# A change to a kernel

A Trainium2 kernel in Tile for eight cores. Each change is traced through the code before it is run; then its result is given, and at the end why.

## The inputs

From the reference program:

~~~python
D_MODEL = 1024
BATCH = 1
SEQ = 2048
DEPTH = 1
CHUNK = 64
QBLK = 128
MIX_WIDTH = D_MODEL
DIFF_QK_DIM = 64
DIFF_V_DIM = 2 * DIFF_QK_DIM
DIFF_HEADS = (MIX_WIDTH // 2) // DIFF_V_DIM
SB_DIM = 64
SB_HEADS = (MIX_WIDTH // 2) // SB_DIM
NUM_BUCKETS = 32
MAX_DISTANCE = 128
D_FF = ((8 * D_MODEL + 3 * 256 - 1) // (3 * 256)) * 256
EPS = 1e-6
DIFF_Q_COLS = DIFF_HEADS * 2 * DIFF_QK_DIM
DIFF_V_COLS = DIFF_HEADS * DIFF_V_DIM
SB_COLS = SB_HEADS * SB_DIM
IN_COLS = 2 * DIFF_Q_COLS + DIFF_V_COLS + 3 * SB_COLS
SPLIT_POINTS = (DIFF_Q_COLS, 2 * DIFF_Q_COLS, 2 * DIFF_Q_COLS + DIFF_V_COLS,
                2 * DIFF_Q_COLS + DIFF_V_COLS + SB_COLS,
                2 * DIFF_Q_COLS + DIFF_V_COLS + 2 * SB_COLS)
kernel_name = "hymba_diffattn_stickbreaking_block"
_drawn_inputs = setup_float32
def setup_float32(seed: int = 0) -> dict:
    key = jax.random.key(0)
    ks = jax.random.split(key, 20)
    f32 = jnp.float32
    def gain(k, shape):
        return 1.0 + 0.05 * jax.random.normal(k, shape, f32)
    return {
        "x": jax.random.normal(ks[0], (BATCH, SEQ, D_MODEL), f32),
        "norm1_w": gain(ks[1], (DEPTH, D_MODEL)),
        "w_in": jax.random.normal(ks[2], (DEPTH, D_MODEL, IN_COLS), f32) * D_MODEL ** -0.5,
        "q_norm_w": gain(ks[3], (DEPTH, DIFF_QK_DIM)),
        "k_norm_w": gain(ks[4], (DEPTH, DIFF_QK_DIM)),
        "lambda_q1": 0.1 * jax.random.normal(ks[5], (DEPTH, DIFF_QK_DIM), f32),
        "lambda_k1": 0.1 * jax.random.normal(ks[6], (DEPTH, DIFF_QK_DIM), f32),
        "lambda_q2": 0.1 * jax.random.normal(ks[7], (DEPTH, DIFF_QK_DIM), f32),
        "lambda_k2": 0.1 * jax.random.normal(ks[8], (DEPTH, DIFF_QK_DIM), f32),
        "diff_out_norm_w": gain(ks[9], (DEPTH, DIFF_V_DIM)),
        "sb_out_norm_w": gain(ks[10], (DEPTH, SB_DIM)),
        "w_out": jax.random.normal(ks[11], (DEPTH, MIX_WIDTH, D_MODEL), f32) * MIX_WIDTH ** -0.5,
        "norm2_w": gain(ks[12], (DEPTH, D_MODEL)),
        "w_gate": jax.random.normal(ks[13], (DEPTH, D_MODEL, D_FF), f32) * D_MODEL ** -0.5,
        "w_up": jax.random.normal(ks[14], (DEPTH, D_MODEL, D_FF), f32) * D_MODEL ** -0.5,
        "w_down": jax.random.normal(ks[15], (DEPTH, D_FF, D_MODEL), f32) * D_FF ** -0.5,
        "rel_bias": 0.5 * jax.random.normal(ks[16], (NUM_BUCKETS, DIFF_HEADS), f32),
    }
def setup_float32(seed=0):
    import zlib
    import numpy as np
    out = dict(_drawn_inputs(seed))
    spreads = {}
    factors = {'lambda_q1': 8.0, 'lambda_k2': 3.289}
    for name, (base, spread) in spreads.items():
        noise = np.random.default_rng([zlib.crc32(name.encode()), seed]).standard_normal(out[name].shape)
        drawn = base * np.exp(spread * noise) if base else spread * noise
        out[name] = __import__('jax').numpy.asarray(drawn.astype(out[name].dtype))
    for name, factor in factors.items():
        out[name] = (out[name] * factor).astype(out[name].dtype)
    return out
def setup_inputs():
    return {k: jnp.asarray(v).astype(jnp.bfloat16) for k, v in setup_float32(0).items()}
~~~

## The kernel

This version passes the check below. Parts that the changes do not touch are left out, as marked.

~~~python
import numpy as np
import concourse.bass as bass
import concourse.tile as tile
from concourse import mybir
from concourse.kernels.custom_comms.mesh import (
    tile_mesh_allgather_device,
    tile_mesh_alltoall_device,
)
AF = mybir.ActivationFunctionType
ALU = mybir.AluOpType
AX = mybir.AxisListType
BF = mybir.dt.bfloat16
F32 = mybir.dt.float32
GROUPS = [list(range(8))]
EPS = 1e-6
NEG = -30000.0
DEBUG = True
def input_shard_spec():
    return {"rel_bias": (None, ("core_a", "core_b"))}
def _bucket(rel):
    nb, max_exact, max_distance = 16, 8, 128
    ret = (rel > 0).astype(np.int64) * nb
    n = np.abs(rel)
    nf = np.maximum(n, 1).astype(np.float32)
    large = max_exact + (
        np.log(nf / np.float32(max_exact))
        / np.float32(np.log(max_distance / max_exact))
        * np.float32(nb - max_exact)
    ).astype(np.int64)
    large = np.minimum(large, nb - 1)
    return ret + np.where(n < max_exact, n, large)
def _constants():
    import ml_dtypes
    bf = ml_dtypes.bfloat16
    ident = np.eye(128, dtype=np.float32)
    rev = ident[:, ::-1]
    p = np.arange(128)
    k = 127 - np.arange(128)
    sbmask = np.where(k[None, :] >= p[:, None], NEG, 0.0)
    cst = np.concatenate([ident, rev, sbmask], axis=1).astype(bf)
    s = np.arange(384)
    onehot = (_bucket(127 - s)[None, :] == np.arange(32)[:, None]).astype(bf)
    comp = np.repeat((np.arange(8) % 2)[:, None], 128, axis=1).astype(np.float32)
    return cst, onehot, comp
class Plan:
    ENGINES = ("PE", "ACT", "DVE", "POOL", "SP", "NONE")
    def __init__(self, slots, t0=0.0):
        self.slots = {k: [t0] * n for k, n in slots.items()}
        self.tasks = []
        self.t0 = t0
        self.holders = {}
    def add(self, eng, cost, fn, deps=(), prio=0.0, acq=(), rel=(), lat=0.0, after=0.0):
        t = {
            "eng": eng, "cost": cost, "fn": fn, "deps": [d for d in deps if d is not None],
            "prio": (prio, len(self.tasks)), "acq": acq, "rel": rel, "lat": lat, "after": after,
            "end": None,
        }
        self.tasks.append(t)
        return t
    def run(self):
        free = {e: self.t0 for e in self.ENGINES}
        pending = list(self.tasks)
        users = {}
        for t in self.tasks:
# ... lines 65 to 68 left out
        while pending:
            best = None
            for e in self.ENGINES:
                cands = []
                for t in pending:
                    if t["eng"] != e or any(d["end"] is None for d in t["deps"]):
                        continue
                    r = max(free[e], t["after"])
                    for d in t["deps"]:
                        same = d["eng"] == e
                        gap = 0.0 if same and e == "PE" else (0.07 if same else 0.2)
                        r = max(r, d["end"] + d["lat"] + gap)
                    ok = True
                    for pool, _ in t["acq"]:
                        if not self.slots[pool]:
                            ok = False
                            break
                        r = max(r, min(self.slots[pool]))
                    if ok:
                        cands.append((r, t))
                if not cands:
                    continue
                te = min(c[0] for c in cands)
                near = [c for c in cands if c[0] <= te + 0.04]
                c = min(near, key=lambda c: c[1]["prio"])
                if best is None or c[0] < best[0]:
                    best = (c[0], c[1], e)
            if best is None:
                for t in pending[:400]:
                    if all(d["end"] is not None for d in t["deps"]):
                        print("STUCK", t["eng"], t["fn"].__qualname__[-60:], t["prio"], t["acq"])
                print("STUCK", self.slots)
            assert best is not None, "no schedulable task"
            start, t, e = best
            for pool, key in t["acq"]:
                s = self.slots[pool]
                s.remove(min(s))
            t["end"] = start + t["cost"]
            if e != "NONE":
                free[e] = t["end"]
            for r in t["rel"]:
                users[r] -= 1
                last[r] = max(last.get(r, 0.0), t["end"])
                if users[r] == 0:
                    self.slots[r[0]].append(last[r] + 0.2)
# ... lines 114 to 118 left out
    def report(self):
        import collections
        nb = int(max(t["end"] for t in self.order) / 10) + 1
        for e in self.ENGINES[:4]:
            h = [0.0] * nb
# ... lines 124 to 128 left out
        for t in self.order:
            n = t["fn"].__qualname__.split("kernel.<locals>.")[-1].split(".")[0] if t["fn"] else "gate"
            a = g.setdefault((n, t["prio"][0]), [1e9, 0])
            a[0] = min(a[0], t["end"] - t["cost"]); a[1] = max(a[1], t["end"])
        for k, v in g.items():
            print("PLAN", k, round(v[0], 1), round(v[1], 1))
def kernel(tc, ins, outs):
# ... lines 136 to 145 left out
    wvec_d = nc.dram_tensor("k_wvec", [1, 384], BF)
    from contextlib import ExitStack
    with ExitStack() as es:
        const = es.enter_context(tc.sbuf_pool(name="const", bufs=1))
        wpool = es.enter_context(tc.sbuf_pool(name="weights", bufs=1))
        pj_cm = tc.sbuf_pool(name="proj", bufs=1, side="right")
        pj = pj_cm.__enter__()
        attn_cm = tc.sbuf_pool(name="attn", bufs=1)
        work_cm = tc.sbuf_pool(name="work", bufs=3)
        small = es.enter_context(tc.sbuf_pool(name="small", bufs=4))
        attn = attn_cm.__enter__()
        work = work_cm.__enter__()
        ps_s = es.enter_context(tc.psum_pool(name="ps_s", bufs=4))
        ps_pd = es.enter_context(tc.psum_pool(name="ps_pd", bufs=1))
        ps_ps = es.enter_context(tc.psum_pool(name="ps_ps", bufs=1))
        ps_d = es.enter_context(tc.psum_pool(name="ps_d", bufs=2))
        xres = [const.tile([128, 1024], BF, name=f"x{h}") for h in range(2)]
        def load_x(h):
            nc.sync.dma_start(
                out=xres[h][:], in_=x[0, bass.ds(pid * 128 + h * 1024, 128), :]
            )
        ET = mybir.EngineType
        ENG = {ET.PE, ET.Activation, ET.DVE, ET.Pool, ET.SP}
# ... lines 169 to 171 left out
        mhalf = const.tile([128, 16], F32, name="mhalf")
        nc.vector.memset(mhalf[:], -0.5)
        warm = const.tile([128, 1], F32, name="warm")
        nc.scalar.activation(warm[:], mhalf[:, 0:1], AF.Tanh)
        cst = const.tile([128, 384], BF, name="cst")
        nc.scalar.dma_start(out=cst[:], in_=cst_d[:, :])
        ident, rev, sbmask = (cst[:, k * 128 : (k + 1) * 128] for k in range(3))
        w1t = pj.tile([128, 8], BF, name="w1t")
        nc.scalar.dma_start(out=w1t[:], in_=ins["norm1_w"][0, :].rearrange("(c p) -> p c", p=128))
        revf = pj.tile([128, 128], F32, name="revf")
        nc.scalar.dma_start(out=revf[:], in_=revf_d[:, :])
        win = pj.tile([128, 8, 448], BF, name="win")
        hd = pid // 2
# ... lines 185 to 192 left out
        ):
            nc.sync.dma_start(
                out=win[:, :, dst : dst + width], in_=wv[:, :, bass.ds(src, width)]
            )
        load_x(1)
        relb = const.tile([32, 1], BF, name="relb")
        nc.sync.dma_start(out=relb[:], in_=ins["rel_bias"][:, :])
        oneh = pj.tile([32, 384], BF, name="oneh")
        nc.sync.dma_start(out=oneh[:], in_=onehot_d[:, :])
        qkw = const.tile([64, 2], BF, name="qkw")
        nc.sync.dma_start(out=qkw[:, 0:1], in_=ins["q_norm_w"][0, :].unsqueeze(1))
        nc.sync.dma_start(out=qkw[:, 1:2], in_=ins["k_norm_w"][0, :].unsqueeze(1))
        lamv = const.tile([128, 4, 64], BF, name="lamv")
        for n, nm in enumerate(("lambda_q1", "lambda_k1", "lambda_q2", "lambda_k2")):
            nc.sync.dma_start(out=lamv[:, n, :], in_=ins[nm][0:1, :].to_broadcast([128, 64]))
        comp = const.tile([128, 1], F32, name="comp")
        nc.sync.dma_start(out=comp[:], in_=comp_d[bass.ds(pid, 1), :].rearrange("o p -> p o"))
        b15 = const.tile([128, 1], BF, name="b15")
        nc.sync.dma_start(out=b15[:], in_=ins["rel_bias"][15:16, :].to_broadcast([128, 1]))
        wsb = const.tile([128, 64], BF, name="wsb")
        nc.sync.dma_start(out=wsb[:], in_=ins["sb_out_norm_w"][0:1, :].to_broadcast([128, 64]))
        wdo = const.tile([128, 128], BF, name="wdo")
        nc.sync.dma_start(out=wdo[:], in_=ins["diff_out_norm_w"][0:1, :].to_broadcast([128, 128]))
        def scale_win(eng, dst, width):
            eng.tensor_tensor(
                out=win[:, :, dst : dst + width], in0=win[:, :, dst : dst + width],
                in1=w1t[:].unsqueeze(2).to_broadcast([128, 8, width]), op=ALU.mult,
            )
        qtd = attn.tile([128, 16, 128], BF, name="qtd")
        qts = attn.tile([128, 16, 128], BF, name="qts")
        ktd = attn.tile([128, 16, 128], BF, name="ktd")
        kt = attn.tile([128, 16, 128], BF, name="kt")
        vt = attn.tile([128, 16, 194], BF, name="vt")
        send = [attn.tile([128, 8, 192], BF, name=f"send{h}") for h in range(2)]
        NF = 3
        fac = [attn.tile([128, 514], F32, name=f"fac{n}") for n in range(NF)]
        nc.vector.memset(qtd[64:128, :, :], 0.0)
        nc.vector.memset(qts[0:64, :, :], 0.0)
        nc.gpsimd.memset(ktd[64:128, :, :], 1.0)
        nc.vector.memset(vt[:, :, 192:193], 1.0)
        for n in range(NF):
            nc.vector.memset(fac[n][:, 0:1], 1.0)
        ones1 = pj.tile([1, 1], F32, name="ones1")
        nc.vector.memset(ones1[:], 1.0)
        pieces = ((0, 0, 4), (0, 4, 8), (1, 0, 8))
        uT = [pj.tile([128, 8, (b - a) * 128], BF, name=f"uT{n}") for n, (h, a, b) in enumerate(pieces)]
        ssall = [pj.tile([1, 8, 128], F32, name=f"ssall{h}") for h in range(2)]
        rcol = const.tile([128, 16], F32, name="rcol")
        ecol = const.tile([128, 16], F32, name="ecol")
        with tc.collective(
            replica_groups=GROUPS, shared_outs=[t[:] for t in uT + ssall], sems=5
        ) as cc:
            def flip(half):
                pt = ps_s.tile([128, 8, 128], BF, name="s")
                for c in range(8):
                    nc.tensor.transpose(
                        pt[:, c, :], xres[half][:, c * 128 : (c + 1) * 128], rev
                    )
                return pt
            def cast(n, mine):
                cc.remote_dma_broadcast_einops(
                    uT[n][:], mine[:].rearrange("p c t -> p (c t)"),
                    remote_sem=cc.sems[n], repeat="R p f -> S p R f",
                )
            def square(half):
                sqj = pj.tile([128, 1024], BF, name="sqj")
                ss = small.tile([128, 1], F32, name="ss1")
                nc.scalar.activation(sqj[:], xres[half][:], AF.Square, accum_out=ss[:])
                return ss
            def row(half, ss):
                prow = ps_d.tile([128, 512], F32, name="pd")
                nc.tensor.matmul(prow[0:1, 0:128], lhsT=ss[:], rhs=revf[:], start=True, stop=True)
                srow = pj.tile([1, 128], F32, name="srow", bufs=2)
                nc.vector.tensor_copy(srow[:], prow[0:1, 0:128])
                cc.remote_dma_broadcast_einops(
                    ssall[half][:], srow[:], remote_sem=cc.sems[3 + half],
                    repeat="R p f -> S p R f",
                )
            mines = [
                pj.tile([128, c1 - c0, 128], BF, name=f"mine{n}")
                for n, (h, c0, c1) in enumerate(pieces)
            ]
            pt = flip(0)
            nc.vector.tensor_copy(mines[0][:], pt[:, 0:4, :])
            nc.scalar.copy(mines[1][:], pt[:, 4:8, :])
            cast(0, mines[0])
            cast(1, mines[1])
            scale_win(nc.vector, 0, 64)
            scale_win(nc.gpsimd, 64, 64)
            scale_win(nc.vector, 128, 64)
            ss = square(0)
            row(0, ss)
            scale_win(nc.gpsimd, 192, 64)
            scale_win(nc.vector, 256, 64)
            scale_win(nc.vector, 320, 128)
            pt = flip(1)
            nc.vector.tensor_copy(mines[2][:, 0:4, :], pt[:, 0:4, :])
            nc.scalar.copy(mines[2][:, 4:8, :], pt[:, 4:8, :])
            cast(2, mines[2])
            ss = square(1)
            row(1, ss)
            for n in range(3):
                cc.wait_inc(cc.sems[n], 16, acquire=[uT[n][:]])
            for half in range(2):
                cc.wait_inc(cc.sems[3 + half], 16, acquire=[ssall[half][:]])
        qkf = const.tile([64, 2], F32, name="qkf")
        wqk = const.tile([64, 1], F32, name="wqk")
        lprod = const.tile([128, 2, 64], F32, name="lprod")
        lsum = const.tile([128, 2], F32, name="lsum")
        lexp = const.tile([128, 2], F32, name="lexp")
        lam1 = const.tile([128, 1], F32, name="lam1")
        coef = const.tile([128, 1], F32, name="coef")
        wdf = const.tile([128, 128], F32, name="wdf")
        wrow = pj.tile([1, 384], BF, name="wrow")
        tb = const.tile([128, 256], BF, name="tb")
        b15f = const.tile([128, 1], F32, name="b15f")
        K = {}
        def k_wqk():
            nc.vector.tensor_copy(qkf[:], qkw[:])
            nc.vector.tensor_scalar(
                out=wqk[:], in0=qkf[:, 0:1], scalar1=qkf[:, 1:2], scalar2=0.125,
                op0=ALU.mult, op1=ALU.mult,
            )
        def k_lam():
            lv = lamv[:].rearrange("p (g t) d -> p g t d", t=2)
            nc.vector.tensor_mul(lprod[:], lv[:, :, 0, :], lv[:, :, 1, :])
            nc.vector.tensor_reduce(out=lsum[:], in_=lprod[:], axis=AX.X, op=ALU.add)
        def k_exp():
            nc.scalar.activation(lexp[:], lsum[:], AF.Exp)
        def k_coef():
            nc.vector.tensor_scalar(
                out=lam1[:], in0=lexp[:, 0:1], scalar1=lexp[:, 1:2], scalar2=1.0 + (0.8 - 0.6),
                op0=ALU.subtract, op1=ALU.add,
            )
            nc.vector.tensor_scalar(
                out=coef[:], in0=lam1[:], scalar1=comp[:], scalar2=-1.0,
                op0=ALU.mult, op1=ALU.mult,
            )
            nc.vector.tensor_scalar(
                out=coef[:], in0=coef[:], scalar1=1.0, scalar2=None, op0=ALU.add
            )
            nc.vector.tensor_scalar(
                out=wdf[:], in0=wdo[:], scalar1=1.0 - (0.8 - 0.6), scalar2=None, op0=ALU.mult
            )
            nc.vector.tensor_copy(b15f[:], b15[:])
        def k_bias():
            K["pw"] = ps_s.tile([128, 512], F32, name="s")
            nc.tensor.matmul(
                K["pw"][0:1, 0:384], lhsT=relb[:], rhs=oneh[:], start=True, stop=True
            )
        def k_row():
            nc.vector.tensor_copy(wrow[:], K["pw"][0:1, 0:384])
        def k_hankel():
            nc.sync.dma_start(out=wvec_d[:, :], in_=wrow[:])
            wap = wvec_d[:, :]
            hank = bass.AP(tensor=wap.tensor, offset=wap.offset, ap=[[1, 128], [1, 256]])
            nc.sync.dma_start(out=tb[:], in_=hank)
        def k_mask():
            nc.vector.memset(tb[0:64, 0:64], NEG)
        RS = {}
        def row_sums(half):
            pc = RS[half] = ps_s.tile([128, 512], F32, name="s")
            for m in range(8):
                nc.tensor.matmul(
                    pc[:, m : m + 1],
                    lhsT=ssall[half][0:1, m, :],
                    rhs=ones1[:], start=True, stop=True,
                )
        def row_ms(half):
            sl = slice(half * 8, half * 8 + 8)
            pc = RS[half]
            ms = RS[half, "m"] = small.tile([128, 8], F32, name="ms_x")
            nc.vector.tensor_scalar(
                out=ms[:], in0=pc[:, 0:8], scalar1=1.0 / 1024, scalar2=EPS,
                op0=ALU.mult, op1=ALU.add,
            )
            nc.vector.tensor_scalar(
                out=ecol[:, sl], in0=ms[:], scalar1=EPS, scalar2=None, op0=ALU.mult
            )
        def row_pow(half):
            sl = slice(half * 8, half * 8 + 8)
            nc.gpsimd.tensor_tensor(
                out=rcol[:, sl], in0=RS[half, "m"][:], in1=mhalf[:, 0:8], op=ALU.pow
            )
        wg = wpool.tile([128, 8, 2816], BF, name="wg")
        wu = wpool.tile([128, 8, 2816], BF, name="wu")
        landed = const.tile([128, 1], BF, name="landed")
        def k_mark():
            K["mark"] = nc.gpsimd.tensor_copy(landed[:], uT[2][:, 7, 1023:1024])
        def k_weights():
            wgv = ins["w_gate"][0].rearrange("(c p) f -> p c f", p=128)
            wuv = ins["w_up"][0].rearrange("(c p) f -> p c f", p=128)
            for q in range(4):
                sl = slice(q * 704, (q + 1) * 704)
                for dst, src in ((wg, wgv), (wu, wuv)):
                    dma = nc.sync.dma_start(out=dst[:, :, sl], in_=src[:, :, sl])
                    tc.add_manual_dep(
                        dma.ins, K["mark"].ins.name,
                        mybir.DependencyInfo(
                            mybir.DependencyClass.Sync, mybir.DependencyReason.DATA
                        ),
                        reason="bulk weights after the gather",
                    )
        head.__exit__(None, None, None)
        pl = Plan(
            {"s": 4, "po": 1, "pv": 1, "pd": 2, "fac": NF, "pb": 3, "a": 3, "at": 3, "e": 3,
             "qkn": 3, "tt": 2, "o": 2, "obd": 2},
            t0=0.0,
        )
        add = pl.add
        def pe(n):
            return n / 1950.0
        def act(n, extra=0.0):
            return n / 1200.0 + 0.06 + extra
        def rms(ss_task, ss, n, width, tag, prio, box, key, eps=EPS):
            def ms():
                t = small.tile([128, width], F32, name="ms_" + tag)
                nc.vector.tensor_scalar(
                    out=t[:], in0=box[ss][:], scalar1=1.0 / n, scalar2=eps,
                    op0=ALU.mult, op1=ALU.add,
                )
                box[key + "m"] = t
            def pw():
                r = small.tile([128, width], F32, name="rs_" + tag)
                nc.gpsimd.tensor_tensor(
                    out=r[:], in0=box[key + "m"][:], in1=mhalf[:, 0:width], op=ALU.pow
                )
                box[key] = r
            a = add("DVE", 0.07, ms, [ss_task], prio)
            return add("POOL", 0.6, pw, [a], prio)
        kready, qready, vready, dready, pj_last = {}, {}, {}, {}, []
        def project(b, prio):
            half, blk = divmod(b, 8)
            if half == 0:
                uv = [uT[c // 4][:, blk, (c % 4) * 128 : (c % 4) * 128 + 128] for c in range(8)]
            else:
                uv = [uT[2][:, blk, c * 128 : c * 128 + 128] for c in range(8)]
            B = {}
            pool, tag = (ps_s, "s") if b in (2, 3) else (ps_d, "pd")
            key = (tag, f"proj{b}")
            def mm(c0):
                def f():
                    if c0 == 0:
                        B["pp"] = pool.tile([128, 512], F32, name=tag)
                    for c in range(c0, c0 + 2):
                        nc.tensor.matmul(
                            B["pp"][:, 0:448], lhsT=uv[c], rhs=win[:, c, :],
                            start=(c == 0), stop=(c == 7),
                        )
                return f
            m = None
            for c0 in (0, 2, 4, 6):
                m = add("PE", pe(896), mm(c0), [m], -2.5 if b < 4 and c0 < 4 else prio,
                        acq=[key] if c0 == 0 else (),
                        after=9.0 if half else (3.0 if c0 > 2 else 0.0))
            def qk():
                return B["pp"][:, 0:256].rearrange("p (g e d) -> p g e d", g=2, e=2)
            def f_sq():
                B["sq"] = small.tile([128, 2, 64], F32, name="sqqk", bufs=2)
                nc.scalar.activation(B["sq"][:], qk()[:, :, 0, :], AF.Square)
            def f_ss():
                B["ss"] = small.tile([128, 2], F32, name="ssqk")
                nc.vector.tensor_reduce(out=B["ss"][:], in_=B["sq"][:], axis=AX.X, op=ALU.add)
            def f_cp():
                B["qkn"] = work.tile([128, 2, 2, 64], BF, name="qkn")
                nc.scalar.activation(
                    B["qkn"][:, :, 1, :], qk()[:, :, 1, :], AF.Copy, scale=rcol[:, b : b + 1]
                )
            def f_v():
                nc.scalar.activation(
                    vt[:, b, 0:192], B["pp"][:, 256:448], AF.Copy, scale=rcol[:, b : b + 1]
                )
            def f_qkn():
                nc.vector.tensor_tensor(
                    out=B["qkn"][:, :, 0, :], in0=qk()[:, :, 0, :],
                    in1=B["r"][:].unsqueeze(2).to_broadcast([128, 2, 64]), op=ALU.mult,
                )
            sq = add("ACT", 0.16, f_sq, [m], prio)
            cp = add("ACT", 0.25, f_cp, [m, rs_task[b // 8]], prio, acq=[("qkn", b)], rel=[key])
            ss = add("DVE", 0.2, f_ss, [sq], prio)
            vready[b] = add("ACT", 0.31, f_v, [m, rs_task[b // 8]], prio, rel=[key])
            r = rms(ss, "ss", 64, 2, "qk", prio, B, "r", ecol[:, b : b + 1])
            qn = add("DVE", 0.2, f_qkn, [r, cp], prio, rel=[key])
            ks = ("s", f"pt{b}")
            def f_t():
                B["pt"] = ps_s.tile([128, 8, 128], BF, name="s")
                nc.tensor.transpose(B["pt"][:, 0, :], B["qkn"][:, 0].rearrange("p e d -> p (e d)"), rev)
                nc.tensor.transpose(B["pt"][:, 1, :], B["qkn"][:, 1].rearrange("p e d -> p (e d)"), ident)
            tr = add("PE", 0.22, f_t, [qn], prio, acq=[ks], rel=[("qkn", b)])
            def f_qd():
                nc.vector.tensor_scalar(
                    out=qtd[0:64, b, :], in0=B["pt"][0:64, 0, :], scalar1=wqk[:], scalar2=None,
                    op0=ALU.mult,
                )
            def f_qs():
                nc.scalar.copy(qts[64:128, b, :], B["pt"][64:128, 0, :])
            def f_k():
                nc.scalar.copy(kt[:, 15 - b, :], B["pt"][:, 1, :])
            def f_kd():
                nc.gpsimd.tensor_copy(ktd[0:64, 15 - b, :], kt[0:64, 15 - b, :])
            qd = add("DVE", 0.19, f_qd, [tr, k1], prio, rel=[ks])
            qs = add("ACT", 0.16, f_qs, [tr], prio, rel=[ks])
            k = add("ACT", 0.16, f_k, [tr], prio, rel=[ks])
            kd = add("POOL", 0.2, f_kd, [k], prio)
            qready[b], kready[b], dready[b] = qs, k, [qd, kd]
            pj_last.append(tr)
        nfac, chain = [0], {}
        sent = {}
        def stick(i, prio):
            half, blk = divmod(i, 8)
            n = i + 1
            B = {}
            prev_scan, prev_key, prev_pv = None, None, None
            for c0 in range(0, n, 4):
                cw = min(4, n - c0)
                prev_scan, prev_key, prev_pv = stick_chunk(
                    i, n, c0, cw, prio, B, prev_scan, prev_key, prev_pv
                )
            def f_sq():
                B["sqo"] = small.tile([128, 64], F32, name="sqo", bufs=2)
                B["sso"] = small.tile([128, 1], F32, name="sso")
                nc.scalar.activation(B["sqo"][:], B["po"][:], AF.Square, accum_out=B["sso"][:])
            def f_cp():
                B["ob"] = small.tile([128, 64], F32, name="ob", bufs=2)
                nc.scalar.copy(B["ob"][:], B["po"][:])
            def f_send():
                nc.vector.scalar_tensor_tensor(
                    out=send[half][:, blk, 128:192], in0=B["ob"][:], scalar=B["r"][:],
                    in1=wsb[:], op0=ALU.mult, op1=ALU.mult,
                )
            sq = add("ACT", 0.2, f_sq, [prev_pv], -3.0, rel=[("po", i)])
            cp = add("ACT", 0.11, f_cp, [prev_pv], -3.0, rel=[("po", i)])
            r = rms(sq, "sso", 64, 1, "so", prio, B, "r")
            sent["s", i] = add("DVE", 0.15, f_send, [r, cp], prio)
        def stick_chunk(i, n, c0, cw, prio, B, prev_scan, prev_key, prev_pv):
            w = cw * 128
            kb = 15 - i + c0
            C = {}
# ... lines 531 to 537 left out
            def f_z():
                z = C["z"] = ps_s.tile([128, 512], F32, name="s")
# ... lines 540 to 554 left out
            def f_th():
                nc.scalar.activation(fb[:, 1 : 1 + w], C["z"][:, 0:w], AF.Tanh, scale=-0.0625)
            def f_f():
                nc.gpsimd.tensor_scalar(
                    out=fb[:, 1 : 1 + w], in0=fb[:, 1 : 1 + w], scalar1=0.5, scalar2=0.5,
                    op0=ALU.mult, op1=ALU.add,
                )
            def f_scan():
                pb = work.tile([128, 514], F32, name="pb")
                init = 1.0 if first else B["pb"][:, 512:513]
                nc.vector.tensor_tensor_scan(
                    out=pb[:, 0 : 1 + w], data0=fb[:, 0 : 1 + w], data1=fb[:, 0 : 1 + w],
                    initial=init, op0=ALU.mult, op1=ALU.bypass,
                )
                B["pb"] = C["pb"] = pb
            def f_sub():
                a = C["a"] = work.tile([128, 512], BF, name="a")
                pb = C["pb"]
                nc.vector.tensor_tensor(
                    out=a[:, 0:w], in0=pb[:, 0:w], in1=pb[:, 1 : 1 + w], op=ALU.subtract
                )
            def f_t():
                pt = C["pt"] = ps_s.tile([128, 8, 128], BF, name="s")
                for t in range(cw):
                    nc.tensor.transpose(pt[:, t, :], C["a"][:, t * 128 : (t + 1) * 128], ident)
            def f_at():
                C["at"] = work.tile([128, 4, 128], BF, name="at")
                nc.scalar.copy(C["at"][:, 0:cw, :], C["pt"][:, 0:cw, :])
            def f_pv():
                if first:
                    B["po"] = ps_ps.tile([128, 64], F32, name="po")
                for t in range(cw):
                    j = i - c0 - t
                    nc.tensor.matmul(
                        B["po"][:], lhsT=C["at"][:, t, :], rhs=vt[:, j, 0:64],
                        start=(first and t == 0), stop=(lastc and t == cw - 1),
                    )
# ... lines 592 to 608 left out
        def diff(i, prio, gate):
            half, blk = divmod(i, 8)
            n = i + 1
            B = {}
            chunks = [[i, i - 1] if i else [i]]
            far = list(range(i - 2, -1, -1))
            chunks += [far[m : m + 4] for m in range(0, len(far), 4)]
            done, pv = 0, None
            for ci, blks in enumerate(chunks):
                pv = diff_chunk(i, n, ci, blks, done, B, prio, pv, gate)
                done += len(blks)
            def f_ob():
                B["ob"] = small.tile([128, 129], F32, name="obd", bufs=2)
                nc.scalar.copy(B["ob"][:], B["pv"][:])
            def f_rl():
                rl = B["rl"] = small.tile([128, 1], F32, name="rl")
                nc.vector.reciprocal(rl[:], B["ob"][:, 128:129])
            def f_send():
                nc.vector.tensor_scalar(
                    out=send[half][:, blk, 0:128], in0=B["ob"][:, 0:128], scalar1=B["rl"][:],
                    scalar2=coef[:], op0=ALU.mult, op1=ALU.mult,
                )
            t = add("ACT", 0.17, f_ob, [pv], -3.0, rel=[("pv", i)], acq=[("obd", i)])
            t = add("DVE", 0.08, f_rl, [t], -3.0)
            sent["d", i] = add("DVE", 0.2, f_send, [t], -3.0, rel=[("obd", i)])
        def diff_chunk(i, n, ci, blks, done, B, prio, prev_pv, gate):
            w = len(blks) * 128
            C = {}
            sk, ek = ("s", f"l{i}_{ci}"), ("e", f"e{i}_{ci}")
            def f_l():
                s = C["s"] = ps_s.tile([128, 512], F32, name="s")
                if ci == 0:
                    nc.tensor.matmul(s[:, 0:w], lhsT=ident, rhs=tb[:, 0:w], start=True, stop=False)
                for t, j in enumerate(blks):
                    nc.tensor.matmul(
                        s[:, t * 128 : (t + 1) * 128], lhsT=ktd[:, 15 - j, :], rhs=qtd[:, i, :],
                        start=(ci > 0), stop=(ci > 0 or t == len(blks) - 1),
                    )
            def f_e():
                e = C["e"] = work.tile([128, 4, 128], BF, name="e")
                ev = e[:].rearrange("p a b -> p (a b)")
                if ci == 0:
                    nc.scalar.activation(ev[:, 0:w], C["s"][:, 0:w], AF.Exp)
                else:
                    nc.scalar.activation(ev[:, 0:w], C["s"][:, 0:w], AF.Exp, bias=b15f[:])
            def f_pv():
                if ci == 0:
                    B["pv"] = ps_pd.tile([128, 129], F32, name="pv")
                for t, j in enumerate(blks):
                    nc.tensor.matmul(
                        B["pv"][:], lhsT=C["e"][:, t, :], rhs=vt[:, j, 64:193],
                        start=(done + t == 0), stop=(done + t == n - 1),
                    )
# ... lines 662 to 670 left out
        L = {}
        h1, hT, u2, htask, hdone = [None] * 2, [None] * 2, [None] * 2, [None] * 2, [[], []]
        def mix(half, prio, arrive):
            B = {}
            def f_yd():
                rv = recv[half]
                yd = B["yd"] = wdp.tile([128, 4, 128], F32, name="yd")
                rr = rv[:, :, 0:128].rearrange("p (h c) d -> p h c d", c=2)
                nc.vector.tensor_add(yd[:], rr[:, :, 0, :], rr[:, :, 1, :])
            def f_sq():
                B["ss"] = small.tile([128, 4], F32, name="yss")
                for h in range(4):
                    sq = small.tile([128, 128], BF, name="ysq", bufs=2)
                    nc.scalar.activation(
                        sq[:], B["yd"][:, h, :], AF.Square, accum_out=B["ss"][:, h : h + 1]
                    )
            def f_msb():
                B["mx"] = wdp.tile([128, 1024], BF, name="mix")
                nc.gpsimd.tensor_copy(
                    B["mx"][:, 512:1024].rearrange("p (r d) -> p r d", r=8),
                    recv[half][:, :, 128:192],
                )
            def f_mh(h):
                def f():
                    nc.vector.scalar_tensor_tensor(
                        out=B["mx"][:, h * 128 : (h + 1) * 128], in0=B["yd"][:, h, :],
                        scalar=B["r"][:, h : h + 1], in1=wdf[:], op0=ALU.mult, op1=ALU.mult,
                    )
                return f
# ... lines 700 to 704 left out
            def f_t(src, key):
                def f():
                    B[key] = ps_d.tile([128, 8, 128], BF, name="pd")
                    for c in range(8):
                        nc.tensor.transpose(
                            B[key][:, c, :], B[src][:, c * 128 : (c + 1) * 128], ident
                        )
                return f
            def f_ev(key, dst, name):
                def f():
                    B[dst] = wdp.tile([128, 8, 128], BF, name=name, bufs=2 if name == "u2" else 1)
                    nc.vector.tensor_copy(B[dst][:], B[key][:])
                return f
# ... lines 718 to 721 left out
            def f_mm(d, c0):
                def f():
                    if c0 == 0:
                        B["pp", d] = ps_d.tile([128, 512], F32, name="pd")
                    for c in range(c0, c0 + 2):
                        nc.tensor.matmul(
                            B["pp", d][:], lhsT=B["mixT"][:, c, :],
                            rhs=L["wo"][:, c, d * 512 : (d + 1) * 512],
                            start=(c == 0), stop=(c == 7),
                        )
                return f
            def f_h(d):
                def f():
                    if d == 0:
                        h1[half] = wdp.tile([128, 1024], F32, name=f"h{half}")
                    nc.vector.tensor_add(
                        h1[half][:, d * 512 : (d + 1) * 512], B["pp", d][:],
                        xres[half][:, d * 512 : (d + 1) * 512],
                    )
                return f
            for d in range(2):
                kd = ("pd", f"wo{half}{d}")
                m = None
                for c0 in (0, 2, 4, 6):
                    m = add("PE", pe(1024), f_mm(d, c0), [ev, m, L["wo_task"]], prio,
                            acq=[kd] if c0 == 0 else ())
                hd_.append(add("DVE", 0.6, f_h(d), [m] + hd_, prio, rel=[kd]))
            def f_sq2():
                B["u"] = wdp.tile([128, 1024], BF, name="mix")
                B["ss2"] = small.tile([128, 1], F32, name="ss1")
                nc.scalar.activation(B["u"][:], h1[half][:], AF.Square, accum_out=B["ss2"][:])
            def f_u():
                nc.vector.scalar_tensor_tensor(
                    out=B["u"][:], in0=h1[half][:], scalar=B["r2"][:], in1=L["w2b"][:],
                    op0=ALU.mult, op1=ALU.mult,
                )
            s2 = add("ACT", 1.03, f_sq2, hd_, prio)
            r2 = rms(s2, "ss2", 1024, 1, "n1", prio, B, "r2")
            uu = add("DVE", 1.2, f_u, [r2], prio)
            k2 = ("pd", f"ut{half}")
            tr2 = add("PE", 0.84, f_t("u", "pt2"), [uu], prio, acq=[k2])
            def f_u2():
                f_ev("pt2", "u2T", "u2")()
                u2[half] = B["u2T"]
                hT[half] = wdp.tile([128, 22, 128], BF, name=f"hT{half}")
            htask[half] = add("DVE", 0.6, f_u2, [tr2], prio, rel=[k2])
        def gateup(half, fg, prio):
            B = {}
            kp = ("pd", f"gu{half}_{fg}")
            def f_mm(q):
                k, t = (0, 0, 2, 2)[q], q % 2
                wt = wg if k == 0 else wu
                def f():
                    if q == 0:
                        B["pp"] = ps_d.tile([128, 4, 128], F32, name="pd")
                    fi = fg * 2 + t
                    for c in range(8):
                        nc.tensor.matmul(
                            B["pp"][:, k + t, :], lhsT=wt[:, c, fi * 128 : (fi + 1) * 128],
                            rhs=u2[half][:, c, :], start=(c == 0), stop=(c == 7),
                        )
                return f
            m = [None]
            for q in range(4):
                m.append(add("PE", pe(1024), f_mm(q), [htask[half], m[-1]], prio,
                             acq=[kp] if q == 0 else ()))
            def f_tt():
                B["tt"] = wdp.tile([128, 2, 128], F32, name="tt", bufs=2)
                nc.scalar.activation(B["tt"][:], B["pp"][:, 0:2, :], AF.Tanh, scale=0.5)
            def f_gg():
                B["gg"] = B["tt"]
                nc.vector.scalar_tensor_tensor(
                    out=B["gg"][:], in0=B["tt"][:], scalar=1.0, in1=B["pp"][:, 0:2, :],
                    op0=ALU.add, op1=ALU.mult,
                )
            def f_h():
                nc.vector.tensor_mul(
                    hT[half][:, fg * 2 : fg * 2 + 2, :], B["gg"][:], B["pp"][:, 2:4, :]
                )
            tt = add("ACT", act(256), f_tt, [m[4]], prio, acq=[("tt", (half, fg))])
            gg = add("DVE", 0.34, f_gg, [tt], prio, )
            hdone[half].append(
                add("DVE", 0.34, f_h, [gg], prio, rel=[("tt", (half, fg)), kp])
            )
        def down(half, d, prio):
            B = {}
            sl = slice(d * 512, (d + 1) * 512)
            ka = ("pd", f"dn{half}_{d}")
            def f_mm(f0):
                def g():
                    if f0 == 0:
                        B["acc"] = ps_d.tile([128, 512], F32, name="pd")
                    for f in (f0, f0 + 1):
                        nc.tensor.matmul(
                            B["acc"][:], lhsT=hT[half][:, f, :], rhs=L["wd"][f // 2][:, f % 2, sl],
                            start=(f == 0), stop=(f == 21),
                        )
                return g
            def f_o():
                o = B["o"] = wdp.tile([128, 512], BF, name="o", bufs=2)
                nc.vector.scalar_tensor_tensor(
                    out=o[:], in0=B["acc"][:], scalar=0.5, in1=h1[half][:, sl],
                    op0=ALU.mult, op1=ALU.add,
                )
            def f_g():
                if "eb" not in L:
                    L["eb"] = wpool.tile([128, 4, 8, 512], BF, name="wg")
                ev = L["eb"][:, half * 2 + d]
                tile_mesh_allgather_device(
                    tc, ev, B["o"][:], "R p f -> S p R f", replica_groups=GROUPS
                )
            def f_s():
                nc.sync.dma_start(
                    out=out[0, half * 1024 : (half + 1) * 1024, sl].rearrange(
                        "(r p) d -> p r d", p=128
                    ),
                    in_=L["eb"][:, half * 2 + d],
                )
            m = None
            for f0 in range(0, 22, 2):
                m = add("PE", pe(1024), f_mm(f0), [m, L["wd_task"]] + hdone[half], prio,
                        acq=[ka] if f0 == 0 else ())
            ok = ("o", (half, d))
            o = add("DVE", 0.62, f_o, [m], prio, acq=[ok], rel=[ka])
            g = add("POOL", 1.0, f_g, [o] + hdone[1], prio, lat=5.0, rel=[ok])
            add("SP", 0.1, f_s, [g], prio)
        k1 = add("DVE", 0.2, k_wqk, (), -2.6, after=2.5)
        k2 = add("DVE", 0.4, k_lam, (), 2.0, after=5.0)
        k3 = add("ACT", 0.1, k_exp, [k2], 2.0)
        k4 = add("DVE", 0.5, k_coef, [k3], 2.0)
        k5 = add("PE", 0.3, k_bias, (), -2.6, acq=[("s", "bias")], after=2.5)
        k6 = add("DVE", 0.47, k_row, [k5], -2.6, rel=[("s", "bias")])
        k7 = add("SP", 3.0, k_hankel, [k6], -2.6, lat=3.0)
        k8 = add("DVE", 0.1, k_mask, [k7], 2.0)
        k9 = add("POOL", 0.1, k_mark, (), -2.6, after=10.0)
        add("SP", 1.0, k_weights, [k9, k7], -2.6)
        rs_task = []
        for h in range(2):
            kr = ("s", f"rs{h}")
            t = add("PE", 0.6, lambda h=h: row_sums(h), (), 4.0 * h - 2.0, acq=[kr], after=2.0 + 6 * h)
            t = add("DVE", 0.2, lambda h=h: row_ms(h), [t], -2.0, rel=[kr])
            rs_task.append(add("POOL", 0.7, lambda h=h: row_pow(h), [t], -2.0))
        for b in range(16):
            project(b, 0.65 * b - 1.5)
        for i in range(16):
            stick(i, float(i))
        gate = add("NONE", 0.0, None, [k8, k4] + [d for b in range(16) for d in dready[b]])
        for i in range(16):
            diff(i, 5.0 + 0.1 * i if i < 8 else 13.0 + 0.3 * (i - 8), gate)
        def f_late():
            pj_cm.__exit__(None, None, None)
            nonlocal wdp
            wdp = es.enter_context(
                tc.sbuf_pool(name="late", bufs=1, side="right", reuse_waits="tile")
            )
            recv.extend(wdp.tile([128, 8, 192], BF, name=f"recv{h}") for h in range(2))
            L["w2b"] = wdp.tile([128, 1024], BF, name="w2b")
            nc.sync.dma_start(
                out=L["w2b"][:], in_=ins["norm2_w"][0:1, :].to_broadcast([128, 1024])
            )
            L["wo"] = wdp.tile([128, 8, 1024], BF, name="wo")
            nc.sync.dma_start(
                out=L["wo"][:], in_=ins["w_out"][0].rearrange("(c p) d -> p c d", p=128)
            )
        wdp, recv = None, []
        L["wo_task"] = add("SP", 0.2, f_late, pj_last, -10.0, lat=10.0)
        def f_a2a(half):
            def f():
                tile_mesh_alltoall_device(tc, recv[half][:], send[half][:], replica_groups=GROUPS)
            return f
        arrive = []
        for half in range(2):
            deps = [sent[k, i] for k in "sd" for i in range(half * 8, half * 8 + 8)]
            arrive.append(
                add("POOL", 1.0, f_a2a(half), deps + [L["wo_task"]], -5.0, lat=4.0)
            )
        def f_fin():
            work_cm.__exit__(None, None, None)
            attn_cm.__exit__(None, None, None)
            fin = es.enter_context(tc.sbuf_pool(name="fin", bufs=1, reuse_waits="tile"))
            L["wd"] = []
            for f in range(11):
                t = fin.tile([128, 2, 1024], BF, name=f"wd{f}")
                nc.sync.dma_start(
                    out=t[:],
                    in_=ins["w_down"][0, f * 256 : (f + 1) * 256, :].rearrange(
# ... lines 908 to 918 left out
        for half in range(2):
            for d in range(2):
                down(half, d, 90.0 + half * 2 + d)
        with tc.manual_schedule(engines=ENG):
            pl.run()
        if DEBUG:
            pl.report()
~~~

## The check

Each version is built for the chip and then run in the instruction-level simulator with its race detector on. The run must end, and the outputs must be finite and agree with the reference within bounds. A version can fail by a data race, a semaphore race, a deadlock, NaN or inf, wrong values, a read of memory that it has not written, or a refusal by the build. The simulator fills memory that was never written with NaN and refuses most reads of bytes that still belong to an earlier tile. Tile gives a tile its slot at its first write; tiles of one tag take their slots in the order in which the code first writes them, while other ready work may be reordered; a deadlock over slots is found when the kernel is built.

## Change 1, to the kernel above

~~~diff
--- before.py
+++ after.py
@@ -14,6 +14,7 @@
 GROUPS = [list(range(8))]
 EPS = 1e-6
 NEG = -30000.0
+LOGIT_SAFE = -1.0
 DEBUG = True
 def input_shard_spec():
     return {"rel_bias": (None, ("core_a", "core_b"))}
@@ -255,9 +256,9 @@
                     remote_sem=cc.sems[n], repeat="R p f -> S p R f",
                 )
             def square(half):
-                sqj = pj.tile([128, 1024], BF, name="sqj")
+                sqj = kt[:, 8 * half : 8 * half + 8, :].rearrange("p a b -> p (a b)")
                 ss = small.tile([128, 1], F32, name="ss1")
-                nc.scalar.activation(sqj[:], xres[half][:], AF.Square, accum_out=ss[:])
+                nc.scalar.activation(sqj, xres[half][:], AF.Square, accum_out=ss[:])
                 return ss
             def row(half, ss):
                 prow = ps_d.tile([128, 512], F32, name="pd")
@@ -349,6 +350,83 @@
             nc.sync.dma_start(out=tb[:], in_=hank)
         def k_mask():
             nc.vector.memset(tb[0:64, 0:64], NEG)
+        bnd = const.tile([1, 4], F32, name="bnd")
+        flag = const.tile([1, 1], mybir.dt.int32, name="flag")
+        def k_bound_t():
+            K["wt"] = ps_s.tile([128, 512], F32, name="s")
+            nc.tensor.matmul(
+                K["wt"][0:1, 0:64], lhsT=wqk[:], rhs=revf[0:64, 64:128], start=True, stop=True
+            )
+        def k_bound():
+            nc.vector.tensor_reduce(
+                out=bnd[:, 0:1], in_=K["wt"][0:1, 0:64], axis=AX.X, op=ALU.max,
+                apply_absolute_value=True,
+            )
+            nc.vector.tensor_reduce(
+                out=bnd[:, 1:2], in_=wrow[:], axis=AX.X, op=ALU.max, apply_absolute_value=True
+            )
+            nc.vector.tensor_scalar(
+                out=bnd[:, 2:3], in0=bnd[:, 0:1], scalar1=65.0, scalar2=bnd[:, 1:2],
+                op0=ALU.mult, op1=ALU.add,
+            )
+            nc.vector.tensor_scalar(
+                out=bnd[:, 3:4], in0=bnd[:, 2:3], scalar1=LOGIT_SAFE, scalar2=None, op0=ALU.is_le
+            )
+            nc.vector.tensor_scalar(
+                out=flag[:], in0=bnd[:, 3:4], scalar1=-1.0, scalar2=1.0, op0=ALU.mult, op1=ALU.add
+            )
+        def row_max():
+            top = work.tile([128, 16], F32, name="top", bufs=1)
+            for i in range(16):
+                cand = small.tile([128, 5], F32, name="cand")
+                far = list(range(i - 2, -1, -1))
+                chunks = [[i, i - 1] if i else [i]]
+                chunks += [far[m : m + 4] for m in range(0, len(far), 4)]
+                for ci, blks in enumerate(chunks):
+                    w = len(blks) * 128
+                    s = ps_s.tile([128, 512], F32, name="s")
+                    if ci == 0:
+                        nc.tensor.matmul(
+                            s[:, 0:w], lhsT=ident, rhs=tb[:, 0:w], start=True, stop=False
+                        )
+                    k0 = 15 - blks[0]
+                    nc.tensor.matmul(
+                        s[:, 0:w], lhsT=qtd[:, i, :], rhs=ktd[:, k0 : k0 + len(blks), :],
+                        start=(ci > 0), stop=True,
+                    )
+                    nc.vector.tensor_reduce(
+                        out=cand[:, ci : ci + 1], in_=s[:, 0:w], axis=AX.X, op=ALU.max
+                    )
+                    if ci:
+                        nc.vector.tensor_scalar(
+                            out=cand[:, ci : ci + 1], in0=cand[:, ci : ci + 1], scalar1=b15f[:],
+                            scalar2=None, op0=ALU.add,
+                        )
+                nc.vector.tensor_reduce(
+                    out=top[:, i : i + 1], in_=cand[:, 0 : len(chunks)], axis=AX.X, op=ALU.max
+                )
+            neg = work.tile([128, 2, 16], BF, name="neg", bufs=1)
+            nc.vector.tensor_scalar(
+                out=neg[:, 0, :], in0=top[:], scalar1=-1.0, scalar2=None, op0=ALU.mult
+            )
+            rest = work.tile([128, 16], F32, name="rest", bufs=1)
+            nc.vector.tensor_add(rest[:], top[:], neg[:, 0, :])
+            nc.vector.tensor_scalar(
+                out=neg[:, 1, :], in0=rest[:], scalar1=-1.0, scalar2=None, op0=ALU.mult
+            )
+            pt = ps_s.tile([128, 8, 128], BF, name="s")
+            nc.tensor.transpose(pt[0:32, 0, :], neg[:].rearrange("p g i -> p (g i)"), ident)
+            rows = work.tile([32, 128], BF, name="rows", bufs=1)
+            nc.vector.tensor_copy(rows[:], pt[0:32, 0, :])
+            for g in range(2):
+                nc.sync.dma_start(
+                    out=qtd[64 + g : 65 + g, :, :],
+                    in_=rows[g * 16 : g * 16 + 16, :].unsqueeze(0),
+                )
+        def guard():
+            unsafe = nc.values_load(flag[0:1, 0:1], min_val=0, max_val=1)
+            with tc.If(unsafe > 0, preferred_fallthrough_block=False):
+                row_max()
         RS = {}
         def row_sums(half):
             pc = RS[half] = ps_s.tile([128, 512], F32, name="s")
@@ -865,7 +943,9 @@
             project(b, 0.65 * b - 1.5)
         for i in range(16):
             stick(i, float(i))
-        gate = add("NONE", 0.0, None, [k8, k4] + [d for b in range(16) for d in dready[b]])
+        kb = add("PE", 0.1, k_bound_t, [k1], 2.0, acq=[("s", "bound")], after=6.0)
+        kb = add("DVE", 0.9, k_bound, [kb, k6], 2.0, rel=[("s", "bound")])
+        gate = add("NONE", 0.0, guard, [k8, k4, kb] + [d for b in range(16) for d in dready[b]])
         for i in range(16):
             diff(i, 5.0 + 0.1 * i if i < 8 else 13.0 + 0.3 * (i - 8), gate)
         def f_late():
~~~

### Trace

1. The diff, hunk by hunk:
   - `LOGIT_SAFE = -1.0` is a new constant.
   - `square` drops the 2 KiB `sqj` in `pj` and writes its squares into `kt[:, 8*half:8*half+8, :]`.
   - New `const` tiles are `bnd` [1,4] F32 and `flag` [1,1] int32.
   - `k_bound_t` takes a `ps_s` tile of tag "s" and reads `wqk` and `revf`. `k_bound` reads that tile and `wrow`, then writes `bnd` and `flag`.
   - `row_max` uses "s" tiles, `cand` (small), and `top`, `neg`, `rest`, `rows` (work, `bufs=1`). It ends with two DMAs into partitions 64 and 65 of `qtd`.
   - `guard` loads `flag` and runs `row_max` under `tc.If`.
   - The plan gains two `kb` tasks, and `gate` now carries `guard`.

2. Does the junk in `kt` reach a reader? For half 0 it fills blocks 0..7, for half 1 blocks 8..15: 8*128 = 1024 bf16 values, the shape of `xres[half]`. The printed readers of `kt` read block `15 - b` after `f_k` has written it. `f_kd` depends on `k`. For b = 0, 7 and 15 the blocks are 15, 8 and 0, so all 16 are overwritten. Square and `f_k` are both tracked ACT writes to one tile. `accum_out` still feeds `ss`. The stick logits sit in left-out lines, but `kready` is set from `k` for them. No stale square is used on the printed lines.

3. Space. The printed `pj` tiles came to about 57,400 bytes with `sqj`; 2,048 go. Additions, padded to 32 bytes: `bnd` 32, `flag` 32, `cand` 4*32 = 128, `top` 64, `rest` 64, `neg` 64, `rows` 256, or 640 in all. While `pj` is open the total falls by 1,408 bytes. Once `late` has replaced `pj`, the left side is 640 bytes larger. The exact total there cannot be formed, since `mix` and `f_fin` are partly left out. The growth is small.

4. The bound. `wqk` is [64,1] F32, written by `k1`, a dependency of the first `kb`. `revf[0:64, 64:128]` has its ones where p + f' = 63, a full antidiagonal, so the product is `wqk` reversed in [1,64]. Both operands are fp32 and the output lies in one bank. `wrow` is written by `k6`, a dependency of the second `kb`. Each column of `bnd` is written before it is read. The reduces run along the free axis with one PSUM operand.

5. Could `revf` or `wrow` be freed first? `f_late` closes `pj` after all 16 projection transposes. The `kb` tasks have priority 2.0 and may start at 6.0. Projections after b = 5 have 0.65b - 1.5 above 2.0, up to 8.25 for b = 15. The bound is therefore planned well ahead of the last transpose.

6. Which way does the branch go? `bnd[:,2]` = 65*max|w| + max|bias| is at least 0, so `is_le -1.0` gives 0 and `flag` = 0*(-1)+1 = 1. The slow path runs on every core. It must be correct, not merely built.

7. `row_max` by hand.
   - i = 0: one chunk, w = 128, k0 = 15, one candidate.
   - i = 7: far = 5..0, chunks of 2, 4, 2; k0 = 8, 10, 14; three candidates.
   - i = 15: far has 14 blocks, chunks 2, 4, 4, 4, 2; five candidates, exactly the width of `cand`; the last k0 is 14, slice 14..15.

   Widest w is 512, one bank. For ci = 0 the identity matmul starts the group and the second adds to it; for ci > 0 the single matmul starts it.

8. Is the bias right with queries on partitions? `tb[p, 128t+f]` is `wvec[p+f+128t]`, symmetric in p and f inside each block, and the mask `[0:64, 0:64]` is symmetric as well. The operand swap leaves the bias intact. Rows 64..127 contribute 0*1, because `qtd` holds zeros and `ktd` ones there.

9. The shift. `neg[:,0]` is bf16(-top) and `neg[:,1]` the remainder. Multiplied by the ones in `ktd`, rows 64 and 65 subtract top from every logit of a query. The far bias `b15f` was included in `cand`. `f_send` divides by column 128, the exponent sum, so a finite common shift cancels. A row always keeps an unmasked key: in the diagonal block, queries below 64 see the other 64 keys.

10. The final DMAs: `rows[g*16:g*16+16, :].unsqueeze(0)` has shape [1,16,128], matching `qtd[64+g:65+g, :, :]`. Its second dimension steps partitions. The Trainium skill's DMA page warns that an SBUF pattern whose non-leading dimension steps partitions is mis-addressed inside partition dim 0. Read literally, partition 0 would supply 2,048 elements from a 128-element row, running into neighbouring tiles. The leading dimension here has count 1; if it is folded away, partition becomes the first real dimension and the 16 rows are read correctly. The printed lines do not settle which form is lowered. This stays an open risk. Finite wrong shifts would largely cancel; NaN or overflow would not.

11. Slots. `row_max` takes "s" tiles without Plan accounting. "s" has four banks; each inner tile has its reader within the block, so one free bank suffices. Could all four be held by tiles whose readers come after the guard? Stick work can be in flight there, and the acquisitions are among the left-out lines of `stick_chunk`. Four holders at that instant is possible but not shown. Projections and the bound have ended by then.

12. Order around the guard. `gate` depends on every `qd` and `kd`, on `k8`, `k4` and `kb`, so `qtd`, `ktd`, `tb`, `b15f` and `flag` are written first. Diff tasks receive `gate`; where they use it is in left-out lines. Tile tracks the DMA writes against reads of `qtd` and supplies the semaphores. How the plan calls a NONE task's function lies in left-out lines of `run`; the report accepts a function there.

13. Weighing. No certain fault follows from the printed lines. Arithmetic, bounds and producers close. The riskiest new access is the DMA from `rows` into `qtd[64 + g : 65 + g, :, :]`; shapes agree, and correctness rests on the count-1 leading dimension being folded. Second is a build deadlock if all four "s" banks are held at the guard. The forecast is a pass, with real doubt on the DMA pattern.

Verdict before the run: it passes the check (chance of passing: 60 in 100).

### Result

The version deadlocked.

~~~text
concourse.bass_interp.DeadlockException: Deadlock detected!
Tile s_1260 (needed by I-1257, BassTileConditionalBlock from kernel.py::428) is waiting for a slot of tag 's' (without tag= or offset=, a tile's tag is its name) of pool 'ps_s' (bufs=4); only 1 of that tag's slots is held (by s_1236), but this control-flow block can't start until as many are free as its body uses.
If the tiles on a line above must be live at the same time, raise bufs= for their tag or give some of them another tag.
Core 0, ins I-1495, InstTensorCopy from kernel.py::595 deadlocked waiting for instruction I-1257, BassTileConditionalBlock from kernel.py::428 to start in instruction I-1495
Core 0, ins I-1497, InstMatmult from kernel.py::719 deadlocked waiting for instruction I-1489, InstMatmult from kernel.py::418 to start in instruction I-1497
Core 0, ins I-1497, InstMatmult from kernel.py::719 deadlocked waiting for instruction I-1257, BassTileConditionalBlock from kernel.py::428 to start in instruction I-1497
Core 0, ins I-1498, InstMatmult from kernel.py::721 deadlocked waiting for instruction I-1492, InstDMACopy from kernel.py::422 to complete in instruction I-1498
Core 0, ins I-1498, InstMatmult from kernel.py::721 deadlocked waiting for instruction I-1493, InstDMACopy from kernel.py::422 to complete in instruction I-1498
Core 0, ins I-1498, InstMatmult from kernel.py::721 deadlocked waiting for instruction I-1497, InstMatmult from kernel.py::719 to start in instruction I-1498
Core 0, ins I-1498, InstMatmult from kernel.py::721 deadlocked waiting for instruction I-1489, InstMatmult from kernel.py::418 to start in instruction I-1498
Core 0, ins I-1500, InstMatmult from kernel.py::719 deadlocked waiting for instruction I-1497, InstMatmult from kernel.py::719 to start in instruction I-1500
Core 0, ins I-1500, InstMatmult from kernel.py::719 deadlocked waiting for instruction I-1498, InstMatmult from kernel.py::721 to start in instruction I-1500
[cut]
~~~

## Trying a fix

The message says I-1257, the `tc.If` block of `guard`, cannot start while s_1236 holds one of the four slots of tag 's', because this block needs free at once as many as its body uses. `row_max` writes far more than four 's' tiles, so it asks for all four. Step 11 reckoned one free bank enough. `gate` does not wait for the stick chunks, so s_1236 is likely a stick tile whose reader is traced after the block and queued behind it. The last lines are cut. A repair must give the body slots that are empty at the guard. Tag 'pd' has two, and its later users, `mix`, `gateup` and `down`, follow the exchange. Only the projections precede; `gate` must also wait for their `f_v` readers, which `dready` does not include.

~~~diff
--- before.py
+++ after.py
@@ -385,5 +385,5 @@
                 for ci, blks in enumerate(chunks):
                     w = len(blks) * 128
-                    s = ps_s.tile([128, 512], F32, name="s")
+                    s = ps_d.tile([128, 512], F32, name="pd")
                     if ci == 0:
                         nc.tensor.matmul(
@@ -415,5 +415,5 @@
                 out=neg[:, 1, :], in0=rest[:], scalar1=-1.0, scalar2=None, op0=ALU.mult
             )
-            pt = ps_s.tile([128, 8, 128], BF, name="s")
+            pt = ps_d.tile([128, 8, 128], BF, name="pd")
             nc.tensor.transpose(pt[0:32, 0, :], neg[:].rearrange("p g i -> p (g i)"), ident)
             rows = work.tile([32, 128], BF, name="rows", bufs=1)
@@ -946,5 +946,8 @@
         kb = add("PE", 0.1, k_bound_t, [k1], 2.0, acq=[("s", "bound")], after=6.0)
         kb = add("DVE", 0.9, k_bound, [kb, k6], 2.0, rel=[("s", "bound")])
-        gate = add("NONE", 0.0, guard, [k8, k4, kb] + [d for b in range(16) for d in dready[b]])
+        gate = add(
+            "NONE", 0.0, guard,
+            [k8, k4, kb] + [d for b in range(16) for d in dready[b] + [vready[b]]],
+        )
         for i in range(16):
             diff(i, 5.0 + 0.1 * i if i < 8 else 13.0 + 0.3 * (i - 8), gate)
~~~

The block now asks for the two slots of 'pd'. With `vready` in `gate`, every reader of a projection tile is traced before it, and no later 'pd' tile can be. The body's tiles are at most 2 KiB, so the banks fit and the pool does not grow. The stick tiles keep 's'. The DMA from `rows` with a leading count of 1 was hidden by the deadlock and may still give wrong values; that is the main doubt. Chance of passing: 74 in 100.

The patched version was refused by the build.

~~~text
ValueError: I-1492: neuron-cc cannot compile the DMA traced at kernel.py:422. Its source access pattern on rows_1490 is [[1, 1], [128, 16], [1, 128]] ([step, count] in elements, after Bass reshaped it to match the other side), starting at element 0. Dim 0 has a step of 1, but dim 0 on SB visits partitions, which are 128 elements apart in this tensor. To stay inside one partition, make that partition dim 0 with a count of 1 and put the steps in later dims, for example tile[p : p + 1, :].rearrange("o (a b) -> o a b", b=...). To visit several partitions, step a multiple of 128 elements, or issue one DMA for each step of dim 0.
~~~

### A second try, on top of the first

The deadlock is gone, and the access it hid now shows. The build refuses I-1492, the DMA at the end of `row_max`. Its source, `rows[g * 16 : g * 16 + 16, :].unsqueeze(0)`, becomes [[1, 1], [128, 16], [1, 128]]. Dim 0 alone visits partitions in SBUF, and here it is the added dim of count 1 with step 1, while the 16 partitions are stepped by dim 1. Step 10 left open whether that first dim would be folded away; it is not. In `qtd` the 16 blocks lie in one partition. A repair can name one partition on each side: row g * 16 + i goes to block i of partition 64 + g, one DMA each, 32 in all. No printed line has another such source.

~~~diff
--- before.py
+++ after.py
@@ -420,8 +420,9 @@
             nc.vector.tensor_copy(rows[:], pt[0:32, 0, :])
             for g in range(2):
-                nc.sync.dma_start(
-                    out=qtd[64 + g : 65 + g, :, :],
-                    in_=rows[g * 16 : g * 16 + 16, :].unsqueeze(0),
-                )
+                for i in range(16):
+                    nc.sync.dma_start(
+                        out=qtd[64 + g : 65 + g, i, :],
+                        in_=rows[g * 16 + i : g * 16 + i + 1, :],
+                    )
         def guard():
             unsafe = nc.values_load(flag[0:1, 0:1], min_val=0, max_val=1)
~~~

Each DMA now has a [1, 128] pattern on both sides with its partition in dim 0, so the refused form is gone. The 32 writes cover partitions 64 and 65 in all 16 blocks, and `neg` puts the rounded part in rows 0..15 and the rest in 16..31. New are 32 completions inside the block, which Tile has to order before the `diff` reads. The slow path's values have not yet been run, so some doubt stays. Chance of passing: 80 in 100.

The patched version passed the check.

The pass shows that both refusals are gone and that the forced slow path meets the bounds in the simulator; the patched version was not run on a chip. The patch cures both faults and gives up no part of the change, though `gate` now also waits for 16 `vready` tasks. "Only the projections precede" is false: `row` also draws a "pd" tile, read before the plan starts. That `mix` follows the exchange rests on left-out lines. No run tested the `vready` term alone.

## Why change 1 failed

Two rules decide the case. A control-flow block whose tiles of a tag are all first written inside it needs as many slots of that tag free at its start as its body uses, by the deadlock message; slots that rotate inside the body do not lower that demand. Before the change the printed lines of the plan held no If, so "s" tiles could rotate one by one.

The DMA rule comes from the build's refusal and agrees with the Trainium skill's DMA page: in SBUF, dim 0 alone visits partitions. No printed earlier DMA stepped them in a later dim.

On a chip. The build stops while the instructions are being ordered, so no program exists and nothing reaches a chip.

The trace in hindsight. Step 11 reached the place and judged it by the wrong test. It said "each inner tile has its reader within the block, so one free bank suffices" and asked whether all four banks could be held. A single outside holder that is not released before the block is enough.

The printed code shows the demand and where an outside holder can come from; the message does not say which task wrote s_1236. `row_max` draws 49 tiles of tag "s", one for each of 48 chunks and one for `pt`. `add("NONE", 0.0, guard, ...)` carries no `acq`, and sticks, with priority up to 15.0, use the same four slots without being dependencies of `gate`. Step 13 ranked the deadlock second, and again only for the case in which all four banks are held.

Step 10 was right to doubt `rows[g * 16 : g * 16 + 16, :].unsqueeze(0)`, but it foresaw only a fault of values, NaN or overflow included, where the build refused the pattern. The patched version issues one DMA per row. The arithmetic of steps 7 to 9 was then run for the first time and met the bounds.

To carry over. When an If is added to a Tile kernel, count the tiles of each shared tag that its body uses, and, where they are all first written inside it, check that that many slots, up to `bufs`, are free at the block's start; an outside tile of that tag still awaiting a reader placed after the block takes one of the tag's slots. In an SBUF DMA pattern, let dim 0 alone step partitions.
